# A change to a kernel

A Trainium2 kernel in raw Bass. Each change is traced through the code before it is run; then its result is given, and at the end why.

## The inputs

From the reference program:

~~~python
D_MODEL = 1024
BATCH = 1
SEQ = 512
DEPTH = 1
D_MIX = D_MODEL
D_A = D_MIX // 2
D_B = D_MIX - D_A
HEAD_A = 64
G_A = D_A // HEAD_A
HEAD_B = 64
H_B = D_B // HEAD_B
CHUNK = 128
DECAY_RANK = 64
ICLR_RANK = 64
LN_EPS = 1e-5
GN_EPS = 64e-5
ALPHA = (2 * DEPTH) ** 0.25
BETA = (8 * DEPTH) ** -0.25
N_COLS_A = 3 * D_A
N_COLS_B = 4 * D_B + DECAY_RANK + ICLR_RANK
N_COLS = N_COLS_A + N_COLS_B
DEPTH_2 = 2
N_MIXERS = 2
N_MLA = (DEPTH_2 + 1) // 2
N_HGRN = DEPTH_2 // 2
MLA_HEADS = 8
MLA_Q_LORA = 512
MLA_KV_LORA = 256
MLA_NOPE = 128
MLA_ROPE = 64
MLA_V = 128
ROPE_BASE = 10000.0
ATTN_BLOCK = 128
HGRN_HEADS = 8
HGRN_DK = D_MODEL // HGRN_HEADS
HGRN_DV = D_MODEL // HGRN_HEADS
HGRN_CHUNK = 32
D_FF = 4 * D_MODEL
EPS = 1e-6
_drawn_inputs = setup_inputs
def setup_inputs(seed=0):
    out = dict(first_inputs(seed))
    for name, value in second_inputs(seed + 1).items():
        if name != "x":
            out[name + "_2"] = value
    return out
def setup_inputs(seed=0):
    import zlib
    import numpy as np
    out = dict(_drawn_inputs(seed))
    spreads = {}
    factors = {'ln_v_g': 7.281,
     'ln_v_b': 28.845,
     'gn_g': 4.516,
     'gn_b': 3.895,
     'hgrn_lb_logits_2': 8.0,
     'b_spatial': 3.641}
    for name, (base, spread) in spreads.items():
        noise = np.random.default_rng([zlib.crc32(name.encode()), seed]).standard_normal(out[name].shape)
        drawn = base * np.exp(spread * noise) if base else spread * noise
        out[name] = __import__('jax').numpy.asarray(drawn.astype(out[name].dtype))
    for name, factor in factors.items():
        out[name] = (out[name] * factor).astype(out[name].dtype)
    return out
~~~

## The kernel

This version passes the check below. Parts that the changes do not touch are left out, as marked.

~~~python
from contextlib import ExitStack
import numpy as np
import concourse.bass as bass
from concourse import mybir
F32 = mybir.dt.float32
F32R = mybir.dt.float32r
I32 = mybir.dt.int32
ALU = mybir.AluOpType
ACT = mybir.ActivationFunctionType
AX = mybir.AxisListType.X
P = 128
def block_kernel(nc, x, c, w_ada, b_ada, w_in, mu_b, ln_v_g, ln_v_b, w_spatial, b_spatial, w0, w_up, a0, a_up,
# ... lines 13 to 15 left out
    T, D = x.shape[1], x.shape[2]
    KT = D // P
    TT = T // P
    DA = D // 2
    JA = DA // P
# ... lines 21 to 25 left out
    NQ = FF // D
# ... lines 27 to 36 left out
    with ctx:
# ... lines 38 to 43 left out
        def sem(name):
            return ctx.enter_context(nc.semaphore(name))
# ... lines 46 to 48 left out
        XH = at("resid", 24, [P, KT, T])
# ... lines 50 to 54 left out
        TMP = [at(f"tmp{n}", 120 + 2 * n, [P, T]) for n in range(6)]
        R1 = at("rstd_a", 132, [P, T])
        R2 = at("rstd_b", 134, [P, T])
        SQA = at("sum_sq", 136, [P, T])
        ONES = at("ones", 138, [P, P])
        IDENT = at("ident", 138.5, [P, P])
        BONES = at("head_ones", 139, [P, P])
        COL = at("cols", 139.5, [P, 192])
        MOD = at("mod", 140.25, [P, 24])
        SMALL = at("small", 140.375, [P, 96])
        CST = at("consts", 140.75, [P, 8])
        XTOK = at("x_tok", 72, [P, TT, D])
# ... lines 67 to 83 left out
        PR = at("p_shift", 106, [P, 2, T + 2])
# ... lines 85 to 102 left out
        S = at("state", 113.25, [P, JA, CH])
# ... lines 104 to 168 left out
        OTOK = at("out_tok", 88, [P, TT, D])
        PB = [ctx.enter_context(nc.psum_tensor(f"bank{n}", [P, 512], F32)) for n in range(8)]
        rows, col_of = [], {}
        for name, src, n in (("gains", norm_gains.rearrange("l a (k p) -> (l a k) p", p=P), 8 * KT),
                             ("b_ada", b_ada.rearrange("(k p) -> k p", p=P), 3 * KT),
# ... lines 174 to 193 left out
        n_rows = sum(r[2] for r in rows)
        def col(name, j=0, n=1, p0=0, p1=P):
            return COL[p0:p1, col_of[name] + j:col_of[name] + j + n]
        def gain(layer, which, k):
            return col("gains", (layer * 4 + which) * KT + k)
        A0 = 0
        B0 = A0 + 3 * JA
        O0 = B0 + 4 * JA + 1
# ... lines 202 to 205 left out
        G0 = F0 + 2 * KT * NQ
        W0 = G0 + 4 * HEADS
# ... lines 208 to 212 left out
        pos_loaded = sem("pos_loaded")
        ada_loaded = [sem("ada_loaded0"), sem("ada_loaded1")]
        w_loaded = [sem("w_loaded0"), sem("w_loaded1")]
# ... lines 216 to 222 stand in the diff
        gate_ready = sem("gate_ready")
        free = {n: sem("free_" + n) for n in ("a", "b", "o", "mi", "h", "mo", "f0", "g", "go", "f1")}
        v_turned = sem("v_turned")
# ... lines 226 to 229 left out
        p_copied, p_free, p_mixed = sem("p_copied"), sem("p_free"), sem("p_mixed")
# ... lines 231 to 253 left out
        mx_out, resid_ready = sem("mx_out"), sem("resid_ready")
        m_relu, m_hid, m_hidlo = sem("m_relu"), sem("m_hid"), sem("m_hidlo")
        nm_dev, pre_sq = sem("nm_dev"), sem("pre_sq")
        f_up, f_dn = [sem("free_up0"), sem("free_up1")], [sem("free_dn0"), sem("free_dn1")]
        g_vt, g_vc = sem("g_vt"), sem("g_vc")
# ... lines 259 to 264 stand in the diff
            step(0, 0, None, None)
            with engine.Fori(0, HEADS // 2 - 1) as g:
# ... lines 267 to 279 left out
        def rwkv_pipeline(engine, step):
            step(0, 0, None, None, None, None)
            step(1, 1, 0, 0, None, None)
            with engine.Fori(0, (NCH - 2) // 3) as g:
# ... lines 284 to 299 left out
        def _(sp):
            sp.dma_start(CSIL[:, 0:KT], c.rearrange("a (p j) -> (a p) j", j=KT)).then_inc(c_loaded, 16)
            for n in range(6):
                if n >= 2:
                    sp.wait_ge(ada_used, n - 1)
                if n == 4:
                    for j in range(2):
                        sp.dma_start(WR[:, j, :, :], w_in_v[:, :, j * P:(j + 1) * P]).then_inc(w_loaded[j], 16)
                sp.dma_start(ADA[:, n % 2], ada_v[:, :, n * T:(n + 1) * T]).then_inc(ada_loaded[n % 2], 16)
            def load(c0, src, r=0, kt=8, m=P):
                if c0 >= 2:
                    sp.wait_ge(w_lo, c0 - 1 + r)
                sp.dma_start(WR[:, c0 % 2, 0:kt, 0:m], src).then_inc(w_loaded[c0 % 2], 16)
            with sp.Fori(1, (O0 - 1) // 2) as i:
# ... lines 314 to 316 left out
            with sp.Fori(0, KT // 2) as i:
# ... lines 318 to 322 left out
            with sp.Fori(0, HEADS) as h:
# ... lines 324 to 327 left out
            with sp.Fori(0, KT // 2) as i:
                for s in range(2):
                    load(V0 + s, mla_o_v[:, :, bass.ds(i * 2 * P + s * P, P)], i * 2)
            def load_mlp(l, j0):
                with sp.Fori(0, NQ) as q:
                    with sp.Fori(0, KT // 2) as i:
                        for s in range(2):
                            load(j0 + s, w1_v[l][:, :, bass.ds(q * D + i * 2 * P + s * P, P)], q * 2 * KT + i * 2)
                    with sp.Fori(0, KT // 2) as i:
# ... lines 337 to 340 left out
            with sp.Fori(1, HEADS + 1) as h1:
                for j, part in enumerate((1, 0, 2, 3)):
                    load(G0 + j, hg_in_v[:, :, bass.ds(h1 * P + (part * D - P), P)], h1 * 4 - 4)
            with sp.Fori(0, KT // 2) as i:
# ... lines 345 to 353 stand in the diff
            gp.memset(IDENT[:, :], 0.0)
            gp.memset(BONES[:, :], 0.0)
# ... lines 356 to 362 left out
            gp.affine_select(out=IDENT[:, :], in_=IDENT[:, :], compare_op=ALU.not_equal, fill=1.0, base=0,
# ... lines 364 to 371 left out
            gp.nop().then_inc(const_ready, 1)
# ... lines 373 to 398 left out
            with gp.Fori(0, O0 // 2) as i:
# ... lines 400 to 438 left out
            gp.tensor_tensor(MSKSD[:, :], MSKS[:, :], MSKD[:, :], ALU.mult).then_inc(const_pool, 1)
# ... lines 440 to 444 left out
            gp.affine_select(out=CMASK[:, :], in_=CMASK[:, :], compare_op=ALU.is_ge, fill=NEG, base=0,
                             pattern=[[-1, P]], channel_multiplier=1).then_inc(const_pool, 1)
# ... lines 447 to 451 left out
            with gp.Fori(0, HEADS) as h:
# ... lines 453 to 456 left out
            with gp.Fori(0, KT // 2) as i:
                for s in range(2):
                    low(V0 + s, i * 2)
            with gp.Fori(0, NQ * KT) as i:
# ... lines 461 to 476 left out
            gp.nop().then_inc(const_pool, 1)
            for s in range(2):
                low(G0 + s)
            add_tile_squares(gp, 2)
            with gp.Fori(1, HEADS * 2) as i:
                for s in range(2):
                    low(G0 + s, i * 2)
            with gp.Fori(0, KT // 2) as i:
                for s in range(2):
                    low(W0 + s, i * 2)
            with gp.Fori(0, NQ * KT) as i:
# ... lines 488 to 490 left out
        def _(pe):
            def job(c0, r, fr, n, kt=8, m=P, hi=AH, lo=AL, k0=0, token_major=False, ready=None):
# ... lines 493 to 509 left out
                mm.then_inc(job_done, 1)
            def hold(*waits):
                waits = [(signal, pe.to_reg(n)) for signal, n in waits]
                pe.wait_ge(const_ready, 1)
# ... lines 514 to 541 stand in the diff
                for k in range(KT):
                    pe.wait_ge(act_lo, KT * USE[use] + k + 1)
                    for s in (c0 % 2, 1 - c0 % 2):
# ... lines 545 to 547 left out
                        if k == KT - 1:
                            mm.then_inc(job_done, 1)
            two_jobs(A0, free["a"], "in")
            for i in range(2, 2 * JA):
                job(A0 + i, 0, free["a"], i + 1)
                if i in (3, 4):
                    modulation(i + 1)
            with pe.Fori(0, JA // 2) as i:
                for s in range(2):
                    job(A0 + 2 * JA + s, i * 2, free["a"], i * 2 + s + 1 + 2 * JA)
            pe.wait_ge(v_gelu, 1)
            pe.wait_ge(gate_ready, 1)
            for j in range(JA):
                for t in range(TT):
                    mm = pe.transpose(PB[4 + j][:, t * P:(t + 1) * P], VFM[:, j, t * P:(t + 1) * P], IDENT[:, :])
                mm.then_inc(v_turned, 1)
            pe.wait_ge(wsp_masked, 1)
            for g in range(NH):
                mm = pe.transpose(PB[2 + g // 4][:, (g % 4) * P:(g % 4 + 1) * P], WSP[:, g, :], IDENT[:, :])
            mm.then_inc(wsp_t, 1)
            with pe.Fori(0, 2 * JA) as i:
                for s in range(2):
                    job(B0 + s, i * 2, free["b"], i * 2 + s + 1)
            job(O0 - 1, 0, free["b"], 4 * JA + 1)
# ... lines 572 to 721 left out
            def norm_sum():
                norms[0] += 1
                pe.wait_ge(nm_dve, norms[0])
                pe.matmul(PB[2][:, :], ONES[:, :], SQA[:, :], start=True, stop=True).then_inc(nm_pe, 1)
# ... lines 726 to 734 left out
            pe.wait_ge(const_pool, 2)
# ... lines 736 to 790 left out
            def mlp(l, j0, use):
# ... lines 792 to 807 left out
                with pe.Fori(1, NQ) as q:
# ... lines 809 to 816 left out
            def hgrn(n, o):
                if o is not None:
# ... lines 819 to 822 left out
                    for t in range(TT):
                        mm = pe.transpose(PB[3][:, t * P:(t + 1) * P], KDEC[:, t * P:(t + 1) * P], IDENT[:, :])
                    mm.then_inc(g_sc, 1)
                if o is None:
                    two_jobs(G0, free["g"], "hgrn")
                    norm_sum()
                elif n is not None:
                    job(G0, n * 4, free["g"], n * 4 + 1)
# ... lines 831 to 839 left out
                if n is not None and o is not None:
                    job(G0 + 1, n * 4, free["g"], n * 4 + 2)
# ... lines 842 to 852 left out
                if n is not None:
                    job(G0 + 2, n * 4, free["g"], n * 4 + 3)
                if o is not None:
                    pe.wait_ge(g_sq, o + 1)
                    pe.matmul(PB[7][:, :], ONES[:, :], OSQ[:, :], start=True, stop=True).then_inc(g_ss, 1)
                if n is not None:
                    job(G0 + 3, n * 4, free["g"], n * 4 + 4)
                    if o is not None:
                        pe.wait_ge(g_sd, o + 1)
                    pe.wait_ge(free["g"], n * 4 + 5)
                    for t in range(TT):
                        mm = pe.transpose(PB[7][:, t * P:(t + 1) * P], VF[:, t * P:(t + 1) * P], IDENT[:, :])
                    mm.then_inc(g_vt, 1)
            hgrn(0, None)
            with pe.Fori(1, HEADS) as h:
                hgrn(h, h - 1)
            hgrn(None, HEADS - 1)
# ... lines 870 to 885 stand in the diff
            def high(c0, r=0, kt=8, m=P):
                act.wait_ge(w_loaded[c0 % 2], (c0 // 2 + 1) * 16 + r * 8)
                if c0 >= 2:
                    act.wait_ge(job_done, c0 - 1 + r)
# ... lines 890 to 898 stand in the diff
                               bias=MOD[:, k:k + 1]).then_inc(act_hi, 1)
            act.sem_inc(free["a"], 2)
            for i in range(3 * JA):
                if i:
                    high(A0 + i + 1)
                act.wait_ge(job_done, A0 + i + 1)
                if i < JA:
                    act.activation(U[:, i, :], PB[(A0 + i) % 2][:, :], ACT.Gelu_apprx_tanh).then_inc(free["a"], 1)
                elif i < 2 * JA:
                    j = i - JA
                    act.activation(VFM[:, j, :], PB[(A0 + i) % 2][:, :], ACT.Gelu_apprx_tanh)\
                        .then_inc(free["a"], 1)
# ... lines 911 to 913 left out
                else:
                    act.activation(SG[:, i - 2 * JA, :], PB[(A0 + i) % 2][:, :], ACT.Silu).then_inc(free["a"], 1)
# ... lines 916 to 932 stand in the diff
            act.activation(PR[:, 0, 1:T + 1], PB[(O0 - 1) % 2][:, :], ACT.Copy).then_inc(p_copied, 1)
            act.wait_ge(p_mixed, 4 * JA + 1)
            act.activation(WAD[0:64, :], WAD[0:64, :], ACT.Tanh).then_inc(lr_tanh, 1)
            for j in range(JA):
                act.wait_ge(lr_done, j + 1)
                act.activation(SIG[:, j, :], PB[(6 + j) % 8][:, :], ACT.Sigmoid, bias=col("w0", j))
            act.drain()
            act.sem_inc(lr_sig, 1)
            for j in range(JA):
                act.wait_ge(lr_done, JA + j + 1)
                act.activation(ICL[:, j, :], PB[2 + j][:, :], ACT.Sigmoid, bias=col("a0", j))
# ... lines 944 to 958 left out
            def values(k):
                for half in range(2):
                    act.activation(VS[:, :, half * CH:(half + 1) * CH],
                                   RKVG[:, 2 * JA:3 * JA, bass.ds(k * CH, CH)], ACT.Copy)
                act.drain()
                act.sem_inc(ch_vs, 1)
            def step(k1, s1, k2, s2, k3, s3):
                if k1 is not None:
# ... lines 967 to 969 left out
                    for a in range(2):
                        rows_ = slice((1 - a) * CH, (2 - a) * CH)
                        act.activation(UV[s1][rows_, a::2, :],
                                       PB[6][rows_, :].rearrange("p (h d) -> p h d", d=HB)[:, a::2, :], ACT.Copy)
                    act.activation(BKT[s1][:, :, :].rearrange(flat), PB[5][:, :], ACT.Copy)
# ... lines 975 to 977 left out
                    act.activation(X1T[:, :, :].rearrange(flat), PB[2][:, 0:JA * CH], ACT.Copy).then_inc(pw_act, 1)
                    values(following(k1))
                if k2 is not None:
                    act.wait_ge(in_pe, k2 * 4 + 2)
                    act.activation(FMT[:, :, :].rearrange(flat), PB[5][:, 0:JA * CH], ACT.Copy)
                    act.activation(TDT[:, :, :].rearrange(flat), PB[6][:, 0:JA * CH], ACT.Copy)
                    act.drain()
                    act.sem_inc(in_act, 1)
                if k1 is not None:
                    act.wait_ge(mv_done, k1 + 1)
                    act.activation(ZS[s1][:, :, :].rearrange(flat), PB[0][:, 0:JA * CH], ACT.Copy).then_inc(mv_read, 1)
                if k1 is not None:
                    act.wait_ge(pw_pe, k1 * 4 + 2)
                    act.activation(X1T[:, :, :].rearrange(flat), PB[2][:, 0:JA * CH], ACT.Copy).then_inc(pw_act, 1)
                if k2 is not None:
                    act.wait_ge(in_pe, k2 * 4 + 3)
                    act.activation(F2[:, :, :].rearrange(flat), PB[5][:, 0:JA * CH], ACT.Copy).then_inc(in_act, 1)
# ... lines 995 to 999 left out
                if k1 is not None:
                    act.wait_ge(pw_pe, k1 * 4 + 3)
                    act.activation(X1T[:, :, :].rearrange(flat), PB[2][:, 0:JA * CH], ACT.Copy).then_inc(pw_act, 1)
# ... lines 1003 to 1010 left out
            for k in range(KT):
# ... lines 1012 to 1014 left out
                act.activation(AH[:, k, :], src, ACT.Copy).then_inc(act_hi, 1)
# ... lines 1016 to 1023 left out
            act.activation(R2[:, :], PB[2][:, :], ACT.Copy, scale=1.0 / D).then_inc(ln_act, 1)
# ... lines 1025 to 1030 left out
            def squares_of(src, n, ready, first):
                for k in range(n):
# ... lines 1033 to 1036 left out
                    act.activation(TMP[(squares[0] - 1) % 2][:, :], src[:, k, :], ACT.Square).then_inc(nm_act, 1)
# ... lines 1038 to 1042 left out
            def pre_norm(layer, which, use, c_next):
                high(c_next + 1)
                for k in range(KT):
                    act.wait_ge(resid_ready, use * KT + k + 1)
                    act.activation(AH[:, k, :], XH[:, k, :], ACT.Copy, scale=gain(layer, which, k))\
                        .then_inc(act_hi, 1)
                    act.activation(M[:, k, :], XH[:, k, :], ACT.Square).then_inc(pre_sq, 1)
# ... lines 1050 to 1064 left out
            for k in range(QL + KVL):
                act.wait_ge(cq_hi, k + 1)
                g = col("q_norm", k) if k < QL else col("kv_norm", k - QL)
                act.activation(CQH[:, k, :], CQ[:, k, :], ACT.Copy, scale=g).then_inc(cqh_ready, 1)
            act.sem_inc(h_q, 1)
            def step(n, sn, o, so, last=False):
# ... lines 1071 to 1077 left out
                def turned(q):
                    act.wait_ge(h_pt, o * TT + q + 1)
                    act.activation(PT[:, q % 2, 0:q + 1, :].rearrange("p b s -> p (b s)"),
                                   PB[4 + q % 2][:, 0:(q + 1) * P], ACT.Copy).then_inc(h_ptr, 1)
# ... lines 1082 to 1087 left out
                if n is not None:
                    act.wait_ge(job_done, n * 4 + H0 + 1)
                    act.activation(QN[sn][:, :], PB[H0 % 2][:, :], ACT.Copy).then_inc(h_q, 1)
# ... lines 1091 to 1099 left out
                if n is not None:
                    act.wait_ge(job_done, n * 4 + H0 + 3)
                    act.activation(KN[sn][:, :], PB[H0 % 2][:, :], ACT.Copy).then_inc(h_q, 1)
# ... lines 1103 to 1105 left out
                if n is not None:
                    act.wait_ge(job_done, n * 4 + H0 + 4)
                    act.activation(VM[sn][:, :, :].rearrange("p t d -> p (t d)"), PB[(H0 + 1) % 2][:, :], ACT.Copy)\
                        .then_inc(h_q, 1)
                if o is not None:
                    act.wait_ge(h_o, o + 1)
                    act.activation(AH[:, bass.ds(o, 1), :], PB[6][:, :].rearrange("p (a t) -> p a t", a=1), ACT.Copy)\
                        .then_inc(act_hi, 1)
            mla_pipeline(act, step)
            def mixer_out(c0, fr_count):
                for k in range(KT):
                    high(c0 + 1 + k)
# ... lines 1118 to 1120 left out
                    act.activation(TMP[(squares[0] - 1) % 2][:, :], M[:, k, :], ACT.Square).then_inc(nm_act, 1)
                deviation(D)
            mixer_out(V0, 0)
            def mlp(l, j0, use):
                act.sem_inc(f_up[l], 2)
                pre_norm(l, 2, use, j0)
                def up(q, first=False):
                    if first:
                        hidden(0, 0, 0)
                        high(j0 + 2)
                        hidden(0, 0, 1)
                    with act.Fori(1 if first else 0, KT // 2) as i:
                        for s in range(2):
                            high(j0 + 1 + s, q * 2 * KT + i * 2)
                            hidden(q, i, s)
                def hidden(q, i, s):
                    if True:
                        if True:
                            act.wait_ge(job_done, j0 + 1 + s + q * 2 * KT + i * 2)
                            act.wait_ge(m_hid, l * NQ * KT + q * KT + i * 2 + s + 1)
                            act.activation(TMP[2 + s][:, :], PB[(j0 + s) % 2][:, :], ACT.Relu)
# ... lines 1142 to 1144 left out
                            act.activation(HH[:, bass.ds(i * 2 + s, 1), :],
                                           TMP[2 + s][:, :].rearrange("p (a t) -> p a t", a=1), ACT.Square)\
                                .then_inc(m_relu, 1)
                def down(q):
                    with act.Fori(0, KT // 2) as i:
                        for s in range(2):
                            high(j0 + KT + 1 + s, q * 2 * KT + i * 2)
# ... lines 1152 to 1154 left out
                with act.Fori(1, NQ - 1) as q:
# ... lines 1156 to 1158 left out
                for k in range(KT):
                    c_next = j0 + 2 * KT * NQ - KT + k + 1
                    if c_next < NJ:
                        high(c_next)
# ... lines 1163 to 1165 left out
                    act.activation(TMP[(squares[0] - 1) % 2][:, :], M[:, k, :], ACT.Square).then_inc(nm_act, 1)
                deviation(D)
            act.wait_ge(lb_diff, 1)
            act.activation(LBS[:, HEADS:3 * HEADS], LBS[:, HEADS:3 * HEADS], ACT.Exp).then_inc(lb_exp, 1)
            mlp(0, F0, 1)
# ... lines 1171 to 1177 stand in the diff
                    act.activation(KDT[:, :, :].rearrange("p t d -> p (t d)"), PB[3][:, :], ACT.Copy)\
                        .then_inc(g_kt, 1)
# ... lines 1180 to 1189 stand in the diff
                    act.activation(QREL[:, :], LREL[:, :], ACT.Exp)
                    act.activation(KREL[:, :], LREL[:, :], ACT.Exp, scale=-1.0)
                    act.activation(KDEC[:, :], TG[0][:, :], ACT.Exp)
# ... lines 1193 to 1198 left out
                if o is not None:
                    act.wait_ge(g_out, o + 1)
                    act.activation(OG[:, :], PB[6][:, :], ACT.Copy)
# ... lines 1202 to 1204 left out
                if n is not None:
                    high(G0 + 4, n * 4)
# ... lines 1207 to 1210 left out
                if n is not None:
                    act.wait_ge(free["g"], n * 4 + 6)
# ... lines 1213 to 1215 left out
                if o is not None:
                    act.wait_ge(g_fin, o + 1)
                    act.activation(HH[:, bass.ds(o, 1), :], OG[:, :].rearrange("p (a t) -> p a t", a=1), ACT.Copy)\
                        .then_inc(act_hi, 1)
                if n is not None:
                    act.wait_ge(g_vt, n + 1)
                    act.activation(VG[:, :, :].rearrange("p t d -> p (t d)"), PB[7][:, :], ACT.Copy)\
                        .then_inc(g_vc, 1)
            hgrn(0, None)
            with act.Fori(1, HEADS) as h:
                hgrn(h, h - 1)
# ... lines 1227 to 1232 stand in the diff
                return ap.unsqueeze(2).broadcast_to([ap.shape[0], ap.shape[1], n])
            def bc1(ap, n):
                return ap.unsqueeze(1).broadcast_to([ap.shape[0], n, ap.shape[1]])
            def tt(out_, a, b, op):
                return dve.tensor_tensor(out_, a, b, op)
            def stt(out_, a, sc, b, op0, op1):
                return dve.scalar_tensor_tensor(out=out_, in0=a, scalar=sc, in1=b, op0=op0, op1=op1)
            def after(signal, n=1):
# ... lines 1241 to 1248 stand in the diff
                if n >= 2:
                    dve.wait_ge(ada_done, n - 1)
                for j in range(KT):
                    acc, w, cj = TMP[n % 2 * 2 + j % 2], ADA[:, n % 2, j, :], CSIL[:, KT + j:KT + j + 1]
                    if j < 2:
                        dve.tensor_scalar(acc[:, :], w, cj, None, MUL)
                    else:
                        if j % 2 == 0:
                            dve.drain()
                        stt(acc[:, :], w, cj, acc[:, :], MUL, ADD)
# ... lines 1259 to 1271 stand in the diff
                dve.drain()
                dve.wait_ge(act_hi, k + 1)
                tt(AL[:, k, :], t[:, :], AH[:, k, :].bitcast(F32), SUB).then_inc(act_lo, 1)
            weigh(4)
            weigh(5)
# ... lines 1277 to 1282 stand in the diff
                                PB[4 + j][:, :].rearrange("p (t f) -> p t f", t=TT))
            dve.drain()
            dve.tensor_reduce(SMALL[:, 0:32], VTOK[:, :, :], AX, ADD)
# ... lines 1286 to 1292 left out
            dve.tensor_reduce(SMALL[:, 32:64], VSQ[:, :, :], AX, ADD).then_inc(v_ms, 1)
# ... lines 1294 to 1302 left out
            tt(vt, vt, bc1(LVB[:, :], TT), ADD).then_inc(v_ready, 1)
            dve.wait_ge(wsp_t, 1)
# ... lines 1305 to 1313 stand in the diff
                stt(dst, TMP[4 + s][:, :], mu, PR[:, s, 1:T + 1], MUL, ADD)
                dve.drain()
                dve.sem_inc(p_free, 1)
                dve.sem_inc(p_mixed, 1)
            for i in range(4 * JA):
                dve.wait_ge(p_copied, i + 1)
                mix(i % 2, RKVG[:, i, :], col("mu", i))
            dve.wait_ge(p_copied, 4 * JA + 1)
            mix(0, WAD[:, :], col("mu", 4 * JA))
            dve.wait_ge(u_ready, 1)
            for j in range(JA):
                dve.wait_ge(sp_done, j + 1)
                t = TMP[4 + j % 2]
                tt(t[:, :].rearrange("p (c t) -> p c t", c=TT), PB[2 + j][:, :].rearrange("p (c t) -> p c t", c=TT),
                   bc1(BSP[:, j, :], TT), ADD)
# ... lines 1329 to 1334 left out
            for j in range(JA):
                dve.tensor_scalar(KKN[:, j, :], K_[:, j, :], col("k_k", j), None, MUL)
# ... lines 1337 to 1339 left out
            for j in range(JA):
                dve.tensor_tensor_scan(CS[:, j, :], RSET[:, :], SIG[:, j, :], 0.0, MUL, ADD)
# ... lines 1342 to 1344 left out
            for j in range(JA):
                t = TMP[4 + j % 2]
                dve.tensor_scalar(t[:, :], ICL[:, j, :], 1.0, col("k_a", j), SUB, MUL)
                dve.drain()
                stt(K_[:, j, :], t[:, :], 1.0, K_[:, j, :], ADD, MUL)
            dve.drain()
            dve.wait_ge(kk_ss, 1)
            for j in range(JA):
                stt(SQB[:, j, :], R_[:, j, :], col("r_k", j), K_[:, j, :], MUL, MUL)
            after(rk_ready)
            dve.wait_ge(kk_sd, 1)
            dve.reciprocal(HST[:, :], HST[:, :])
            after(kk_rs)
# ... lines 1358 to 1366 left out
            tt(ID2[:, :], IDENT[:, 0:CH], IDENT[:, CH:P], ADD)
            dve.wait_ge(g_silu, 1)
            dve.wait_ge(const_pool, 1)
# ... lines 1370 to 1486 left out
            dve.sem_inc(free["o"], 2)
            for k in range(KT):
                dve.wait_ge(job_done, O0 + k + 1)
                stt(M[:, k, :], PB[(O0 + k) % 2][:, :], MOD[:, 2 * KT + k:2 * KT + k + 1], XH[:, k, :], MUL, ADD)\
                    .then_inc(free["o"], 1)
# ... lines 1492 to 1504 left out
            dve.sem_inc(free["mi"], 2)
            def residual_tiles(r, new_tile, layer, which):
                for k in range(KT + 2):
# ... lines 1508 to 1512 left out
                    if 1 <= k <= KT:
                        dve.sem_inc(resid_ready, 1)
# ... lines 1515 to 1523 left out
            def add_squares(n):
                for k in range(n):
# ... lines 1526 to 1530 left out
                    else:
                        tt(SQA[:, :], SQA[:, :], t[:, :], ADD).then_inc(nm_sq, 1)
                    dve.drain()
                dve.sem_inc(nm_dve, 1)
            def inverse(dst):
                devs[0] += 1
                dve.wait_ge(nm_dev, devs[0])
                dve.reciprocal(dst[:, :], R2[:, :])
                dve.drain()
# ... lines 1540 to 1570 left out
            for k in range(QL + KVL):
# ... lines 1572 to 1581 left out
                dve.wait_ge(job_done, I0 + k + 1)
                tt(CQ[:, k, :], PB[(I0 + k) % 2][:, :], R1[:, :], MUL)
                dve.drain()
                dve.sem_inc(free["mi"], 1)
# ... lines 1586 to 1588 left out
            dve.wait_ge(job_done, H0)
# ... lines 1590 to 1609 left out
            dve.wait_ge(const_pool, 2)
            def step(n, sn, o, so, last=False):
# ... lines 1612 to 1635 left out
                if n is not None:
                    dve.wait_ge(job_done, n * 4 + H0 + 2)
# ... lines 1638 to 1649 left out
            def read_mixer(c0, fr):
                dve.sem_inc(fr, 2)
                for k in range(KT):
                    dve.wait_ge(job_done, c0 + k + 1)
# ... lines 1654 to 1661 left out
            def one_square(k):
# ... lines 1663 to 1667 left out
                else:
                    tt(SQA[:, :], SQA[:, :], t[:, :], ADD).then_inc(nm_sq, 1)
                dve.drain()
            read_mixer(V0, free["mo"])
            n = HEADS
            l0, l1 = col("lb", 0, n), col("lb", n, n)
# ... lines 1674 to 1677 left out
            after(lb_diff)
            add_to_residual(0, 1, 0, 2)
            def mlp(l, j0):
# ... lines 1681 to 1683 left out
                def up(q):
                    with dve.Fori(0, KT // 2) as i:
                        for s in range(2):
                            n = l * NQ * KT + q * KT + i * 2 + s
                            dve.wait_ge(m_relu, n * 2 + 1)
                            tt(TMP[4 + s][:, :], TMP[2 + s][:, :], TMP[2 + s][:, :], MUL)
                            after(m_hid)
                            dve.wait_ge(m_relu, n * 2 + 2)
                            tt(HL[:, bass.ds(i * 2 + s, 1), :], TMP[4 + s][:, :].rearrange("p (a t) -> p a t", a=1),
                               HH[:, bass.ds(i * 2 + s, 1), :].bitcast(F32), SUB).then_inc(m_hidlo, 1)
                def down(q, first):
                    with dve.Fori(0, KT // 2) as i:
                        for s in range(2):
                            dve.wait_ge(job_done, q * 2 * KT + i * 2 + j0 + KT + s + 1)
# ... lines 1698 to 1701 left out
                            else:
                                tt(m, ps, m, ADD).then_inc(f_dn[l], 1)
# ... lines 1704 to 1707 left out
                inverse(R1)
                tt(R1[:, :], R1[:, :], R1[:, :], MUL)
                dve.drain()
                with dve.Fori(1, NQ - 1) as q:
# ... lines 1712 to 1714 left out
                for k in range(KT):
                    dve.wait_ge(job_done, j0 + 2 * KT * NQ - KT + k + 1)
                    tt(M[:, k, :], PB[(j0 + k) % 2][:, :], M[:, k, :], ADD).then_inc(f_dn[l], 1)
                    dve.drain()
                    tt(M[:, k, :], M[:, k, :], R1[:, :], MUL)
                    after(mx_out)
# ... lines 1721 to 1724 left out
                if l == 0:
                    dve.sem_inc(free["g"], 2)
                    add_to_residual(0, 3, 1, 0)
# ... lines 1728 to 1734 stand in the diff
            dve.reciprocal(LBS[:, 0:n], LBS[:, 0:n])
            dve.drain()
            tt(LBS[:, n:2 * n], LBS[:, n:2 * n], LBS[:, 0:n], MUL)
            tt(LBS[:, 2 * n:3 * n], LBS[:, 2 * n:3 * n], LBS[:, 0:n], MUL)
            dve.drain()
            tt(LBS[:, 2 * n:3 * n], LBS[:, n:2 * n], LBS[:, 2 * n:3 * n], ADD)
            dve.drain()
            tt(LBS[:, 0:n], LBS[:, 2 * n:3 * n], LBS[:, n:2 * n], SUB)
# ... lines 1743 to 1748 stand in the diff
                    dve.wait_ge(job_done, n * 4 + G0 + j + 1)
                    tt(dst[:, :], PB[(G0 + j) % 2][:, :], R1[:, :], MUL).then_inc(free["g"], 1)
                if o is not None:
                    dve.wait_ge(const_pool, 3)
# ... lines 1753 to 1755 left out
                if n is not None:
# ... lines 1757 to 1761 left out
                    dve.tensor_scalar(FG[:, :], FG[:, :], LBH[:, 1:2], LBH[:, 0:1], MUL, ADD)
                    after(g_f)
                    dve.tensor_scalar(KG[:, :], FG[:, :], -1.0, 1.0, MUL, ADD)
                if o is not None:
                    dve.wait_ge(g_inc, o + 1)
                    for k in range(T // HC - 1):
# ... lines 1768 to 1770 left out
                        else:
                            stt(ST[:, k + 1, :], ST[:, k, :], EBL[:, k:k + 1], ps, MUL, ADD).then_inc(g_st, 1)
                        dve.drain()
                if n is not None:
                    dve.wait_ge(g_ln, n + 1)
                    dve.tensor_tensor_scan(BG[:, :], HRST[:, :], TG[2][:, :], 0.0, MUL, ADD)
# ... lines 1777 to 1781 left out
                    after(g_diff)
# ... lines 1783 to 1785 left out
                    after(g_ops)
                    scaled(2, VF)
                if o is not None:
# ... lines 1789 to 1791 left out
                    stt(OG[:, :], OG[:, :], col("o_norm"), OSD[:, :], MUL, MUL)
# ... lines 1793 to 1795 left out
                    after(g_fin)
# ... lines 1797 to 1803 left out
            with dve.Fori(1, HEADS) as h:
                hgrn(h, h - 1)
            hgrn(None, HEADS - 1)
            his[0] += 8
            dve.drain()
# ... lines 1809 to 1818 stand in the diff
       'mla_w_in_2', 'mla_q_norm_2', 'mla_kv_norm_2', 'mla_w_uq_2', 'mla_w_ukv_2', 'mla_w_o_2', 'hgrn_w_in_2',
       'hgrn_lb_logits_2', 'hgrn_o_norm_2', 'hgrn_w_o_2', 'mlp_w1_2', 'mlp_w2_2']
# ... lines 1821 to 1834 left out
~~~

## The check

Each version is built for the chip and then run in the instruction-level simulator with its race detector on. The run must end, and the outputs must be finite and agree with the reference within bounds. A version can fail by a data race, a semaphore race, a deadlock, NaN or inf, wrong values, a read of memory that it has not written, or a refusal by the build. The simulator fills memory that was never written with NaN and refuses most reads of bytes that still belong to an earlier tile. The race detector takes semaphore waits and drains, with what follows from them, as order. Queue order serves between TensorE's matmuls and transposes, except in the row-tile case below; on another engine it does not order a compute instruction's write after an earlier compute instruction's read, whatever the distance. It also counts as data races, when nothing orders them, two engines on one PSUM bank and 32-partition quadrant, reads included; two matmuls from different row tiles of one tiling mode into one bank and quadrant; and two Pool instructions in which different Q7 cores both read or both write the same 16 partitions, the cores being counted from each operand's start partition. A wait on an engine's compute instruction covers its earlier compute instructions. Most reads of SBUF or PSUM bytes last written under another tensor's name are refused, padding included.

## Change 1, to the kernel above

~~~diff
--- before.py
+++ after.py
@@ -216,7 +216,7 @@
         w_hi, w_lo = sem("w_hi"), sem("w_lo")
         job_done = sem("job_done")
         act_hi, act_lo = sem("act_hi"), sem("act_lo")
-        const_ready, const_pool, colz = sem("const_ready"), sem("const_pool"), sem("cols_ready")
+        const_ready, const_pool = sem("const_ready"), sem("const_pool")
         x_turned, x_read, par_turned = sem("x_turned"), sem("x_read"), sem("par_turned")
         ada_used, ada_part = sem("ada_used"), sem("ada_part")
         c_ready, ada_done, mod_ready = sem("c_ready"), sem("ada_done"), sem("mod_ready")
@@ -259,6 +259,7 @@
         g_silu3, g_f, g_ln, g_diff, g_exp, g_ops, g_sc, g_at, g_kt, g_inc, g_st, g_out, g_sq, g_ss, g_sd, g_fin = (
             sem("g_" + n) for n in ("silu3", "f", "ln", "diff", "exp", "ops", "sc", "at", "kt", "inc", "st", "out",
                                     "sq", "ss", "sd", "fin"))
+        out_h = sem("out_h")
         out_t, out_r, stored = sem("out_t"), sem("out_r"), sem("stored")
         block = ctx.enter_context(nc.Block())
         def mla_pipeline(engine, step):
@@ -345,9 +346,12 @@
                 for s in range(2):
                     load(W0 + s, hg_o_v[:, :, bass.ds(i * 2 * P + s * P, P)], i * 2)
             load_mlp(1, E0)
-            sp.wait_ge(out_r, TT * 2)
-            sp.dma_start(out[0].rearrange("(t p) d -> p t d", p=P), OTOK[:, :, :]).then_inc(stored, 16)
-            sp.wait_ge(stored, 16)
+            out_v = out[0].rearrange("(t p) d -> p t d", p=P)
+            sp.wait_ge(out_h, TT)
+            sp.dma_start(out_v[:, :, 0:T], OTOK[:, :, 0:T]).then_inc(stored, 16)
+            sp.wait_ge(out_r, TT)
+            sp.dma_start(out_v[:, :, T:2 * T], OTOK[:, :, T:2 * T]).then_inc(stored, 16)
+            sp.wait_ge(stored, 32)
         @block.gpsimd
         def _(gp):
             gp.memset(ONES[:, :], 1.0)
@@ -514,28 +518,29 @@
                 for signal, n in waits:
                     pe.wait_ge(signal, n)
             pe.wait_ge(const_ready, 1)
+            def modulation(n):
+                pe.wait_ge(ada_part, n + 1)
+                for b in range(4):
+                    for a in range(2):
+                        mm = pe.matmul(PB[6][:, 4 * n + b:4 * n + b + 1], TMP[n % 2 * 2 + a][:, b * P:(b + 1) * P],
+                                       ONES[:, 0:1], start=(a == 0), stop=(a == 1))
+                mm.then_inc(ada_done, 1)
+            modulation(0)
+            modulation(1)
             pe.wait_ge(par_loaded, 16 * sum(1 for r in rows if r[0]))
             for t in range(2):
                 mm = pe.transpose(PB[7][:, t * P:(t + 1) * P], ROWS[:, t, :], IDENT[:, :])
             mm.then_inc(par_turned, 1)
             pe.wait_ge(x_loaded, 16)
             for k in range(KT):
-                if k == 7:
-                    pe.wait_ge(colz, 1)
+                if k >= 6:
+                    pe.wait_ge(x_read, k - 5)
                 for t in range(TT):
-                    mm = pe.transpose(PB[k][:, t * P:(t + 1) * P], XTOK[:, t, k * P:(k + 1) * P], IDENT[:, :])
+                    mm = pe.transpose(PB[k % 6][:, t * P:(t + 1) * P], XTOK[:, t, k * P:(k + 1) * P], IDENT[:, :])
                 mm.then_inc(x_turned, 1)
+            modulation(2)
+            modulation(3)
             pe.wait_ge(x_read, KT)
-            def modulation(n):
-                pe.wait_ge(ada_part, n + 1)
-                for b in range(4):
-                    col_ps = PB[7 if n < 4 else 6][:, 4 * n + b:4 * n + b + 1]
-                    for a in range(2):
-                        mm = pe.matmul(col_ps, TMP[n % 2 * 2 + a][:, b * P:(b + 1) * P], ONES[:, 0:1],
-                                       start=(a == 0), stop=(a == 1))
-                mm.then_inc(ada_done, 1)
-            for n in range(4):
-                modulation(n)
             def two_jobs(c0, fr, use):
                 pe.wait_ge(w_lo, c0 + 2)
                 pe.wait_ge(fr, 2)
@@ -870,16 +875,15 @@
             eight_jobs(W0, free["go"], "hgrn_o", hi=HH, lo=HL)
             norm_sum()
             mlp(1, E0, "mlp1")
-            pe.wait_ge(resid_ready, 5 * KT)
-            for t in range(TT):
-                if t:
-                    pe.wait_ge(out_r, 2 * t)
-                for k in range(KT):
-                    mm = pe.transpose(PB[2 + k // 4][:, (k % 4) * P:(k % 4 + 1) * P], XH[:, k, t * P:(t + 1) * P],
-                                      IDENT[:, :])
+            for k in range(KT):
+                pe.wait_ge(resid_ready, 4 * KT + k + 1)
+                for t in range(TT):
+                    mm = pe.transpose(PB[2 * t + k // 4][:, (k % 4) * P:(k % 4 + 1) * P],
+                                      XH[:, k, t * P:(t + 1) * P], IDENT[:, :])
                 mm.then_inc(out_t, 1)
         @block.scalar
         def _(act):
+            act.wait_ge(ada_loaded[0], 16)
             act.dma_start(XTOK[:, :, :], x[0].rearrange("(t p) d -> p t d", p=P)).then_inc(x_loaded, 16)
             act.wait_ge(c_loaded, 16)
             act.activation(CSIL[:, KT:2 * KT], CSIL[:, 0:KT], ACT.Silu).then_inc(c_ready, 1)
@@ -890,9 +894,10 @@
                 act.activation(WH[:, c0 % 2, 0:kt, 0:m], WR[:, c0 % 2, 0:kt, 0:m], ACT.Copy).then_inc(w_hi, 1)
             for k in range(KT):
                 act.wait_ge(x_turned, k + 1)
-                act.activation(XH[:, k, :], PB[k][:, :], ACT.Copy).then_inc(x_read, 1)
+                act.activation(XH[:, k, :], PB[k % 6][:, :], ACT.Copy).then_inc(x_read, 1)
             high(0)
             high(1)
+            act.drain()
             act.wait_ge(mod_ready, 1)
             for k in range(KT):
                 act.activation(AH[:, k, :], XH[:, k, :], ACT.Identity, scale=MOD[:, KT + k:KT + k + 1],
@@ -916,17 +921,21 @@
             act.drain()
             act.sem_inc(u_ready, 1)
             act.sem_inc(free["b"], 2)
+            def shifted(i, s):
+                high(B0 + 1 + s, i * 2)
+                act.wait_ge(job_done, B0 + 1 + s + i * 2)
+                act.wait_ge(p_free, i * 2 + s + 1)
+                act.activation(PR[:, s, 1:T + 1], PB[(B0 + s) % 2][:, :], ACT.Copy).then_inc(p_copied, 1)
+                act.drain()
+                act.sem_inc(free["b"], 1)
+            shifted(0, 0)
             act.wait_ge(v_ms, 1)
             act.activation(SMALL[:, 64:96], SMALL[:, 32:64], ACT.Sqrt, scale=1.0 / HB, bias=CST[:, 0:1])\
                 .then_inc(v_sd, 1)
-            with act.Fori(0, 2 * JA) as i:
+            shifted(0, 1)
+            with act.Fori(1, 2 * JA) as i:
                 for s in range(2):
-                    high(B0 + 1 + s, i * 2)
-                    act.wait_ge(job_done, B0 + 1 + s + i * 2)
-                    act.wait_ge(p_free, i * 2 + s + 1)
-                    act.activation(PR[:, s, 1:T + 1], PB[(B0 + s) % 2][:, :], ACT.Copy).then_inc(p_copied, 1)
-                    act.drain()
-                    act.sem_inc(free["b"], 1)
+                    shifted(i, s)
             high(O0)
             act.wait_ge(job_done, O0)
             act.wait_ge(p_free, 4 * JA + 1)
@@ -1171,7 +1180,10 @@
             pre_norm(1, 0, 2, G0)
             deviation(D)
             def hgrn(n, o):
-                if n is not None and o is not None:
+                if o is None:
+                    high(G0 + 2)
+                    high(G0 + 3)
+                elif n is not None:
                     high(G0 + 1, n * 4)
                 if o is not None:
                     act.wait_ge(g_sc, o + 1)
@@ -1180,10 +1192,12 @@
                 if n is not None:
                     act.wait_ge(free["g"], n * 4 + 3)
                     act.activation(FG[:, :], TG[2][:, :], ACT.Sigmoid).then_inc(g_silu3, 1)
-                    high(G0 + 2, n * 4)
+                    if o is not None:
+                        high(G0 + 2, n * 4)
                     act.wait_ge(g_f, n + 1)
                     act.activation(TG[2][:, :], FG[:, :], ACT.Ln).then_inc(g_ln, 1)
-                    high(G0 + 3, n * 4)
+                    if o is not None:
+                        high(G0 + 3, n * 4)
                     act.wait_ge(free["g"], n * 4 + 4)
                     act.activation(QG[:, :], TG[1][:, :], ACT.Silu).then_inc(g_silu3, 1)
                     act.wait_ge(g_diff, n + 1)
@@ -1227,6 +1241,11 @@
             hgrn(None, HEADS - 1)
             mixer_out(W0, 2 * KT)
             mlp(1, E0, 3)
+            for a in range(2):
+                act.wait_ge(out_t, KT // 2 * (a + 1))
+                for t in range(TT if a == 0 else TT // 2):
+                    act.activation(OTOK[:, t, a * T:(a + 1) * T], PB[2 * t + a][:, :], ACT.Copy)\
+                        .then_inc(out_h if a == 0 else out_r, 1)
         @block.vector
         def _(dve):
             def bc(ap, n):
@@ -1241,8 +1260,6 @@
                 dve.drain()
                 dve.sem_inc(signal, n)
             MUL, ADD, SUB = ALU.mult, ALU.add, ALU.subtract
-            dve.wait_ge(par_turned, 1)
-            dve.tensor_copy(COL[:, 0:n_rows], PB[7][:, 0:n_rows]).then_inc(colz, 1)
             dve.wait_ge(c_ready, 1)
             def weigh(n):
                 dve.wait_ge(ada_loaded[n % 2], 16 * (n // 2 + 1))
@@ -1259,13 +1276,18 @@
                 dve.drain()
                 dve.sem_inc(ada_used, 1)
                 dve.sem_inc(ada_part, 1)
-            for n in range(4):
-                weigh(n)
+            weigh(0)
+            weigh(1)
+            dve.wait_ge(par_turned, 1)
+            dve.tensor_copy(COL[:, 0:n_rows], PB[7][:, 0:n_rows])
+            weigh(2)
+            weigh(3)
             dve.wait_ge(ada_done, 4)
-            tt(MOD[:, 0:2 * KT], PB[7][:, 0:2 * KT], col("b_ada", 0, 2 * KT), ADD)
+            tt(MOD[:, 0:2 * KT], PB[6][:, 0:2 * KT], col("b_ada", 0, 2 * KT), ADD)
             dve.drain()
             dve.tensor_scalar(MOD[:, KT:2 * KT], MOD[:, KT:2 * KT], 1.0, None, ADD).then_inc(mod_ready, 1)
             dve.drain()
+            dve.wait_ge(x_read, KT)
             for k in range(KT):
                 t = TMP[4 + k % 2]
                 dve.tensor_scalar(t[:, :], XH[:, k, :], MOD[:, KT + k:KT + k + 1], MOD[:, k:k + 1], MUL, ADD)
@@ -1277,6 +1299,8 @@
             dve.wait_ge(ada_done, 6)
             tt(MOD[:, 2 * KT:3 * KT], PB[6][:, 2 * KT:3 * KT], col("b_ada", 2 * KT, KT), ADD).then_inc(gate_ready, 1)
             dve.tensor_scalar(XH[:, :, :], XH[:, :, :], ALPHA, None, MUL)
+            dve.memset(PR[:, :, 0:1], 0.0)
+            after(p_free, 2)
             for j in range(JA):
                 dve.wait_ge(v_turned, j + 1)
                 dve.tensor_copy(VTOK[:, :, :].rearrange("p (t g) d -> p t (g d)", t=TT)[:, :, j * P:(j + 1) * P],
@@ -1305,9 +1329,6 @@
             for a in range(2):
                 dve.tensor_copy(WSPT[:, 4 * a:4 * a + 4, :].rearrange("p g t -> p (g t)"), PB[2 + a][:, :])
             after(wsp_r)
-            dve.wait_ge(x_read, KT)
-            dve.memset(PR[:, :, 0:1], 0.0)
-            after(p_free, 2)
             def mix(s, dst, mu):
                 tt(TMP[4 + s][:, :], PR[:, s, 0:T], PR[:, s, 1:T + 1], SUB)
                 dve.drain()
@@ -1728,7 +1749,6 @@
                 else:
                     add_to_residual(1, 3, None, None)
             mlp(0, F0)
-            inverse(R1)
             dve.wait_ge(lb_exp, 1)
             tt(LBS[:, 0:n], LBS[:, n:2 * n], LBS[:, 2 * n:3 * n], ADD)
             dve.drain()
@@ -1743,6 +1763,7 @@
             dve.drain()
             dve.tensor_scalar(LBS[:, n:2 * n], LBS[:, 0:n], -1.0, 1.0, MUL, ADD)
             dve.drain()
+            inverse(R1)
             dve.wait_ge(const_pool, 3)
             def hgrn(n, o):
                 def scaled(j, dst):
@@ -1809,10 +1830,9 @@
             read_mixer(W0, free["go"])
             add_to_residual(1, 1, 1, 2)
             mlp(1, E0)
-            for t in range(TT):
-                dve.wait_ge(out_t, t + 1)
-                for a in range(2):
-                    dve.tensor_copy(OTOK[:, t, a * T:(a + 1) * T], PB[2 + a][:, :]).then_inc(out_r, 1)
+            dve.wait_ge(out_t, KT)
+            for t in range(TT // 2, TT):
+                dve.tensor_copy(OTOK[:, t, T:2 * T], PB[2 * t + 1][:, :]).then_inc(out_r, 1)
     return nc
 INS = ['x', 'c', 'w_ada', 'b_ada', 'w_in', 'mu_b', 'ln_v_g', 'ln_v_b', 'w_spatial', 'b_spatial', 'w0', 'w_up', 'a0',
        'a_up', 'k_k', 'k_a', 'r_k', 'gn_g', 'gn_b', 'w_out', 'ln_g', 'ln_b', 'positions_2', 'norm_gains_2',
~~~

### Trace

1. The hunks in order.
   - Semaphores: `colz` goes, `out_h` comes.
   - SP: two output stores gated by `out_h` and `out_r`, and `stored` reaches 32.
   - PE start: `modulation(0..1)` move ahead of the parameter transposes and 2..3 after the x transposes, all into PB[6]. The x transposes use PB[k % 6].
   - PE end: transposes per k into PB[2*t + k//4].
   - ACT start: a wait on `ada_loaded[0]`, reads of PB[k % 6], and a drain.
   - ACT middle: `shifted(0, 0)` goes before the `v_ms` wait.
   - ACT hgrn: head 0 takes `high(G0 + 2)` and `high(G0 + 3)` early. ACT end: copies to OTOK.
   - DVE: the COL copy after `weigh(1)`, MOD from PB[6], a moved `x_read` wait, the PR memset earlier, `inverse(R1)` later, and two of the last eight copies.

2. Does the start form a cycle? ACT waits for `ada_loaded[0]` at 16; SP issues ADA load 0 without a wait. ACT then issues x and makes `c_ready`. DVE runs `weigh(0)`, `weigh(1)` and PE runs `modulation(0)`, `(1)`. DVE waits for `par_turned`, which PE gives next without needing DVE. `weigh(2)` waits for `ada_done` 1 and `weigh(3)` for 2, both already due. PE's x transposes wait only on `x_loaded` and ACT's `x_read`, then modulations 2 and 3 take `ada_part` 3 and 4. SP's load 4 waits for `ada_used` 3, from `weigh(2)`; `high(0)` follows. No cycle.

3. Can ACT's wait of 16 be met by another increment? Load 2 also raises `ada_loaded[0]`, but it follows `ada_used` 1, hence `weigh(0)`, hence `c_ready`, which ACT issues after that very wait. Only load 0 can meet it.

4. PSUM at the start. x tile 0 goes to bank 0, tile 5 to bank 5, tile 6 to bank 0 after `x_read` 1, tile 7 to bank 1 after `x_read` 2. ACT read those banks before giving those counts. Bank 7 holds only the parameter rows, so the lost `colz` wait has no write to protect until the v transposes with PB[4 + j]; PE reaches them after `gate_ready`, an increment of a DVE instruction behind the COL copy. Bank 6: columns 4n..4n+3, each column's start/stop pair closed before the next begins. The Trainium skill's PSUM page states that a first matmul clears written-bits and not data, so columns 0..15 survive. DVE reads them after `ada_done` 4; `modulation(4)` waits for `ada_part` 5, made after that read. The v transposes into bank 6 also follow `gate_ready`.

5. TMP: `weigh(2)` rewrites TMP[0], TMP[1] after `ada_done` 1; `weigh(3)` rewrites TMP[2], TMP[3] after 2. ONES is under `const_ready`, still ahead of `modulation(0)`. Whether ROWS shares bytes with TMP, now that `weigh(0)` precedes `par_turned`, lies in left-out allocation lines.

6. XH used to be ordered by PE waiting for all of `x_read` before any modulation. Now `mod_ready` implies only `x_read` 2. Does a reader lose its order? ACT reads its own XH after the new `act.drain()`. DVE reads XH after `dve.wait_ge(x_read, KT)`. PE still waits for `x_read` KT before `two_jobs` reuses banks 0 and 1. COL is read by DVE after the drains of `weigh(2)` and `weigh(3)`. Closed.

7. PR is 2 x 514 x 4 = 4112 bytes from 106 KiB. The memset now follows `weigh(5)` and its drains rather than the `wsp_r` copies. If ADA lies there, its last read is in `weigh(5)`, drained. Other residents of 106..110 KiB are in left-out lines; nothing printed overlaps. ACT's wide PR write still waits for `p_free` 1 or 2, given by `after`, which drains first.

8. Does `shifted(0, 0)` before `v_ms` block? It needs `high(B0 + 1)`, `job_done` B0+1 and `p_free` 1. PE reaches job B0 after the v transposes (`v_gelu`, `gate_ready`) and the `wsp_masked` transposes, none waiting on `v_sd`. `free["b"]` already stands at 2. So ACT passes, gives `v_sd`, then does `shifted(0, 1)` with `p_free` 2. At (1, 0) it needs `p_free` 3, from DVE's first mix, which is reachable since `v_sd` is given. Trips 1..7 remain in the loop, so 16 copies in all, and the last wait `4 * JA + 1` = 17 holds with 2 + 16 = 18 available.

9. Head 0 prefetch: `high(G0 + 2)` needs `job_done` G0+1 and `high(G0 + 3)` needs G0+2; ACT's preceding `deviation(D)` depends on PE's `norm_sum`, which comes after `two_jobs`. SP loads G0+2 after `w_lo` G0+1 and G0+3 after `w_lo` G0+2. The latter needs Pool's `low` of the same weights, but load G0+3 waits only for r=0 count G0+2, made by `low(G0 + 1)` before `add_tile_squares`. The weight order G0+2, G0+3, G0+4 is kept, and later heads retain their calls. `hgrn(None, 7)` takes neither branch.

10. `inverse(R1)` moved behind the LBS arithmetic: `lb_exp` comes from ACT before `mlp(0, F0, 1)`, and `nm_dev` does not depend on LBS. The reciprocal is drained before `scaled` reads R1.

11. The end. For k = 0, PE waits for `resid_ready` 33 and writes banks 0, 2, 4, 6; for k = 4..7 it writes 1, 3, 5, 7, and the last wait is 40. Could bank 0, 1 or 2 still be read? DVE's last reads of banks 0 and 1 into M and ACT's norm read lie before `inverse` and the residual adds that give these counts. ACT reads even banks at `out_t` 4 while PE writes odd ones. At `out_t` 8 ACT reads banks 1 and 3, DVE reads 5 and 7: no shared bank. `out_h` reaches 4, `out_r` 2 + 2 = 4, each wait asking for the full total. `stored` is read only at 32, the full count of both stores, as the DMA page of the Trainium skill requires.

12. OTOK spans 88..104 KiB and ACT now writes it. Earlier ACT accesses are ordered by `nm_dev`, then DVE's `resid_ready`, then PE's `out_t`. All four t and both halves are written under the name OTOK before the stores, and the T-wide halves cover D = 1024.

13. No fault follows from the printed lines. The riskiest access is the early PR write, closed on the printed side by the drains of `weigh(5)` and by `p_free`; a hidden overlap with the v scratch is the remaining doubt. The forecast is a pass.

Verdict before the run: it passes the check (chance of passing: 77 in 100).

### Result

The version passed the check.

## Why change 1 passed

A near version failed with a data race:

~~~text
RaceCondition: Single-core race (core 0)
READ(resid_52) without proper synchronization with prior op WRITE(resid_52) which is Activation instruction #5, but this READ is only synchronized with Activation instructions through #4.
Prior Instruction I-5353 : ACT Activation wait:S[x_turned]>=3 out=[dt.float32@resid_52_set+1024:[[4096, 128], [1, 512]]] in=[dt.float32@bank2_set:[[512, 128], [1, 512]], 0, 1, 0] func=ActivationFunctionType.Copy  update:S[x_read]++1
[cut]
~~~

From that version to this one:

~~~diff
--- before.py
+++ after.py
@@ -884,4 +884,5 @@
         @block.scalar
         def _(act):
+            act.wait_ge(ada_loaded[0], 16)
             act.dma_start(XTOK[:, :, :], x[0].rearrange("(t p) d -> p t d", p=P)).then_inc(x_loaded, 16)
             act.wait_ge(c_loaded, 16)
@@ -897,4 +898,5 @@
             high(0)
             high(1)
+            act.drain()
             act.wait_ge(mod_ready, 1)
             for k in range(KT):
@@ -1286,4 +1288,5 @@
             dve.tensor_scalar(MOD[:, KT:2 * KT], MOD[:, KT:2 * KT], 1.0, None, ADD).then_inc(mod_ready, 1)
             dve.drain()
+            dve.wait_ge(x_read, KT)
             for k in range(KT):
                 t = TMP[4 + k % 2]
~~~

The weakest place is the read of `XH` for the first layer's activations. The parent's PE waited for `pe.wait_ge(x_read, KT)` before any `modulation`, so `mod_ready` implied all eight `x_read` counts. Now modulations 2 and 3 come first. PE's last x tile, k = 7, waits only for `x_read` 2, so `mod_ready` orders just the copies of k = 0 and 1.

The near version shows it. Its message names the write at `wait:S[x_turned]>=3`, which is k = 2, at element offset 1024 = 2 x 512. The read is synchronized only through the instruction before it, the k = 1 copy, which fits `x_read` 2. The reader is not named. By the printed waits it is ACT's own `act.activation(AH[:, k, :], XH[:, k, :], ACT.Identity, ...)` at k = 2, which stood behind `mod_ready` alone. DVE's `tensor_scalar` on `XH` at k = 2 follows its own waits for `act_hi` 1 and 2, whose ACT instructions come after all eight copies, and a wait on an engine's compute instruction covers its earlier compute ones.

This version orders ACT's read by `act.drain()` before ACT's wait for `mod_ready`, and also puts `dve.wait_ge(x_read, KT)` before DVE's loop. The deciding rule, from the check's text and the message, is that between compute instructions off TensorE only waits and drains, with what follows from them, count as order. The Trainium skill's Vector page likewise reports stale same-engine reads on DVE without a semaphore. For ACT it reports the same for an accumulator output used as the next scale. Which of the two lines alone would suffice is not run.

On a chip. No chip run of this version is shown, and a pass in the simulator leaves that open.

The trace in hindsight. Step 6 decided it: "`mod_ready` implies only `x_read` 2" is exactly the depth in the near version's message, and it names both lines added for `XH`, of which the drain is the one that orders ACT's own read. Step 9 has one false phrase, "needs Pool's `low` of the same weights": load G0+3 waits for `w_lo` G0+2, given by `low(G0 + 1)`, the earlier weights in that slot, as the same sentence goes on to say. The counts in steps 4, 8 and 11 recount correctly: `x_read` 1 and 2, 16 copies with 18 `p_free`, `resid_ready` 33 to 40, `out_r` 4. Steps 5, 7 and 12 rest partly on left-out lines, and step 8 on the unprinted job body. The pass settles the doubts about ROWS with TMP and about early PR as far as the simulator checks them.

To carry over. When a full-count wait is moved behind work whose semaphore later guards readers, recount how many producer steps that semaphore still implies, and check each reader, the producing engine included, for its own wait or drain.
